# A change to a kernel

A Trainium2 kernel in raw Bass. Each change is traced through the code before it is run; then its result is given, and at the end why.

## The inputs

From the reference program:

~~~python
D_MODEL = 1024
BATCH = 1
SEQ = 1024
DEPTH = 1
DEC_BATCH = 8
DEC_SEQ = 8
PAST_LEN = 1024
PAGE_SIZE = 128
N_MIXERS = 4
GROUP_WIDTH = D_MODEL // N_MIXERS
GROUP_HEADS = 4
HEAD_DIM = GROUP_WIDTH // GROUP_HEADS
HG_DK = HEAD_DIM
HG_DV = HEAD_DIM
GLA_DK = HEAD_DIM // 2
GLA_DV = HEAD_DIM
GLA_GATE_RANK = 16
GLA_GATE_NORM = 16.0
GLA_CHUNK = 32
RW_DECAY_RANK = 32
RW_A_RANK = 32
RW_GATE_RANK = 64
RW_PROJ = 3 * GROUP_WIDTH + RW_DECAY_RANK + RW_A_RANK + RW_GATE_RANK
RW_GN_EPS = 64e-5
SB_BLOCK = 128
SB_BIAS_INIT = -6.0
D_FF = 4 * D_MODEL
RMS_EPS = 1e-6
IN_WIDTHS = (GROUP_WIDTH, GROUP_WIDTH, GROUP_WIDTH, GROUP_WIDTH,
             RW_PROJ,
             GROUP_WIDTH, GROUP_WIDTH, GROUP_WIDTH,
             GROUP_HEADS * GLA_DK, GROUP_HEADS * GLA_DK, GROUP_WIDTH, GLA_GATE_RANK, GROUP_WIDTH)
IN_COLS = sum(IN_WIDTHS)
F32 = jnp.float32
kernel_name = 'hymba_style_hgrn2_rwkv7_stickbreak_gla_step'
~~~

The reference program's inputs, by name, type and shape:

~~~text
x_prompt: float32 [1, 1024, 1024]
x_sample: float32 [8, 8, 1024]
cache_sb_k: float32 [1, 80, 128, 4, 64]
cache_sb_v: float32 [1, 80, 128, 4, 64]
page_table: int32 [8, 8]
state_hgrn: float32 [1, 8, 4, 64, 64]
state_rwkv: float32 [1, 8, 4, 64, 64]
state_rwkv_shift: float32 [1, 8, 896]
state_gla: float32 [1, 8, 4, 32, 64]
norm_mix_pre: float32 [1, 1024]
norm_mix_post: float32 [1, 1024]
norm_ffn_pre: float32 [1, 1024]
norm_ffn_post: float32 [1, 1024]
w_in: float32 [1, 1024, 3472]
w_out: float32 [1, 1024, 1024]
w_up: float32 [1, 1024, 4096]
w_down: float32 [1, 4096, 1024]
hg_lb: float32 [1, 256]
hg_norm: float32 [1, 64]
rw_mu: float32 [1, 896]
rw_w0: float32 [1, 256]
rw_w2: float32 [1, 32, 256]
rw_a0: float32 [1, 256]
rw_a2: float32 [1, 32, 256]
rw_g2: float32 [1, 64, 256]
rw_k_k: float32 [1, 256]
rw_k_a: float32 [1, 256]
rw_r_k: float32 [1, 4, 64]
rw_ln_w: float32 [1, 256]
rw_ln_b: float32 [1, 256]
sb_bias: float32 [1, 4]
gla_a2: float32 [1, 16, 128]
gla_a_b: float32 [1, 128]
gla_norm: float32 [1, 64]
~~~

## The kernel

This version passes the check below. Parts that the changes do not touch are left out, as marked.

~~~python
import itertools
import math
from contextlib import ExitStack
import concourse.bass as bass
from concourse import mybir
F32 = mybir.dt.float32
F32R = mybir.dt.float32r
BF16 = mybir.dt.bfloat16
U32 = mybir.dt.uint32
I32 = mybir.dt.int32
ALU = mybir.AluOpType
ACT = mybir.ActivationFunctionType
AX = mybir.AxisListType.X
P = 128
D = 1024
T = 1024
NB, NS = 8, 8
SMP = NB * NS
TOK = T + SMP
KD = D // P
NT = T // P + 1
FF = 4 * D
H, HD = 4, 64
GW = H * HD
# ... lines 25 to 53 left out
def build(nc, A, O):
# ... lines 55 to 57 left out
    with ctx:
        sems = {}
        def S(name):
            if name not in sems:
                sems[name] = ctx.enter_context(nc.semaphore(name))
            return sems[name]
        NWORDS = 53208
        with nc.sbuf_tensor("arena", [P, NWORDS], F32) as arena_tensor:
            arena = arena_tensor
        ps = ctx.enter_context(nc.psum_tensor("ps", [P, 8, 512], F32))
# ... lines 68 to 100 left out
        upper = take(P)
        upper_eq = take(P)
        upper8 = take(P)
        upper8_eq = take(P)
# ... lines 105 to 117 left out
        PR = used[0]
# ... lines 119 to 126 left out
        NR = used[0]
# ... lines 128 to 130 left out
        WR = used[0]
# ... lines 132 to 195 left out
        def make_identity(pool):
            step = chain(pool, "pool")
            step(pool.memset(ident, 0.0))
            step(pool.affine_select(out=ident, in_=ident, compare_op=ALU.not_equal, fill=1.0, base=0,
# ... lines 200 to 202 left out
        def make_constants(pool):
# ... lines 204 to 208 left out
            for lv, m in enumerate(LEVELS[3:]):
# ... lines 210 to 212 left out
                step(pool.affine_select(out=v, in_=v, compare_op=ALU.is_ge, fill=0.0, base=0,
                                        pattern=[[-2 * m, nb], [0, m]], channel_multiplier=1))
                step(pool.affine_select(out=v, in_=v, compare_op=ALU.is_ge, fill=0.0, base=m - 1,
                                        pattern=[[2 * m, nb], [0, m]], channel_multiplier=-1))
            for lv, m in enumerate(LEVELS):
# ... lines 218 to 223 left out
                step(pool.affine_select(out=v, in_=v, compare_op=ALU.is_ge, fill=0.0, base=-m,
                                        pattern=[[-2 * m, nb], [0, m]], channel_multiplier=1))
                step(pool.affine_select(out=v, in_=v, compare_op=ALU.is_ge, fill=0.0, base=2 * m - 1,
                                        pattern=[[2 * m, nb], [0, m]], channel_multiplier=-1))
                for q in range(2):
                    half = slice(64 * q, 64 * q + 64)
                    step(pool.tensor_tensor(low_half[half, lv, :], mask_tmp[half, half], ident[half, half], ALU.add))
            for q in range(2):
                half = slice(64 * q, 64 * q + 64)
# ... lines 233 to 236 left out
            step(pool.memset(upper, 1.0))
            step(pool.affine_select(out=upper, in_=upper, compare_op=ALU.is_ge, fill=0.0, base=-1,
                                    pattern=[[1, P]], channel_multiplier=-1))
            step(pool.memset(upper_eq, 1.0))
            step(pool.affine_select(out=upper_eq, in_=upper_eq, compare_op=ALU.is_ge, fill=0.0, base=0,
                                    pattern=[[1, P]], channel_multiplier=-1))
            step(pool.memset(neg_tri, -1.0))
            step(pool.affine_select(out=neg_tri, in_=neg_tri, compare_op=ALU.is_ge, fill=0.0, base=0,
# ... lines 245 to 247 left out
            step(pool.affine_select(out=neg_big, in_=neg_big, compare_op=ALU.is_ge, fill=-3.0e4, base=-1,
                                    pattern=[[1, P]], channel_multiplier=-1))
            step(pool.memset(seqmask, 1.0))
            step(pool.affine_select(out=seqmask, in_=seqmask, compare_op=ALU.is_ge, fill=0.0, base=0,
                                    pattern=[[-NS, NB]], channel_multiplier=1))
            step(pool.affine_select(out=seqmask, in_=seqmask, compare_op=ALU.is_ge, fill=0.0, base=NS - 1,
                                    pattern=[[NS, NB]], channel_multiplier=-1))
            step(pool.tensor_tensor(upper8, up_mask[:, 1, :], up_mask[:, 2, :], ALU.add))
            step(pool.tensor_tensor(upper8, upper8, up_mask[:, 3, :], ALU.add))
            step(pool.tensor_tensor(upper8_eq, upper8, ident, ALU.add))
            pool.tensor_scalar(neg_big8, upper8[:, 0:SMP], 3.0e4, -3.0e4, ALU.mult, ALU.add)\
# ... lines 259 to 280 left out
        def norm_in_vector(dve):
            def evac(i):
                r = rows(i)
                for half in range(2):
# ... lines 285 to 287 left out
                    g = gain_pre[:, 4 * half:4 * half + 4].unsqueeze(2).broadcast_to([P, 4, r])
# ... lines 289 to 346 left out
        def project_sync(sp):
            w_in = A["w_in"][0].rearrange("(k p) c -> p k c", p=P)
            for u, (name, a, cw) in enumerate(W_UNITS):
# ... lines 350 to 354 left out
        def project_tensor(pe):
            pe.wait_ge(S("hT"), 2 * NT)
            n = 0
            for u, (name, a, cw) in enumerate(T_UNITS):
# ... lines 359 to 377 left out
            for g, name in enumerate(W_GROUPS):
# ... lines 379 to 390 left out
        def project_act(act):
            act.wait_ge(S("hT"), 2 * NT)
            act.wait_ge(S("shiftT"), 1)
            for n, (name, kind, a, tg) in enumerate(JOBS):
# ... lines 395 to 424 left out
        def project_vector(dve):
# ... lines 426 to 429 left out
            for u, (name, a, cw) in enumerate(W_UNITS):
# ... lines 431 to 442 left out
        def stage_out_gpsimd(pool):
            for m, (name, i) in enumerate(NAT_JOBS):
# ... lines 445 to 475 left out
        def sb_tensor(pe):
            pe.wait_ge(S("proj_out"), len(JOBS))
            pe.wait_ge(S("consts"), 1)
            def scores(n):
# ... lines 480 to 482 left out
                for c in range(2):
                    rws = slice(64 * c, 64 * c + 64)
                    ins = pe.matmul(ps[:, 2 * (n % 3) + c, 0:w], skT[rws, pr, kt * P:kt * P + P],
                                    sqT[rws, pr, q0:q0 + w], start=True, stop=False, skip_group_check=True)
# ... lines 487 to 543 left out
        def softplus(dve, n):
# ... lines 545 to 554 left out
            if kt >= 4 * G:
                dve.wait_ge(S("sb_sp"), n + 1)
                dve.tensor_tensor(sb_sp[:, n % 3, :, 0:P], sb_sp[:, n % 3, :, 0:P],
                                  upper.unsqueeze(1).broadcast_to([P, 2, P]), ALU.mult).then_inc(S("sb_spm"), 1)
# ... lines 559 to 655 left out
        def decode_tensor(pe):
# ... lines 657 to 669 left out
            def scores(j):
# ... lines 671 to 675 left out
                else:
                    pe.wait_ge(S("d_z"), j)
                    pe.wait_ge(S("d_kT"), 4 * j)
                    for b in range(NB):
                        rws, c0 = slice(32 * (b % 4), 32 * (b % 4) + 32), b // 4 * P
                        for pr in range(2):
                            ins = pe.matmul(ps[rws, 2, c0:c0 + P], q_pad[:, pr, b, :, :], kT_page[:, b, pr, :],
# ... lines 683 to 708 left out
            def outputs(j):
# ... lines 710 to 714 left out
                else:
                    pe.wait_ge(S(f"d_v{j % 2}"), 128 * ((j + 1) // 2))
                    for b in range(NB):
                        rws, c0 = slice(32 * (b % 4), 32 * (b % 4) + 32), b // 4 * GW
                        ins = pe.matmul(ps[rws, 4, c0:c0 + GW], d_w[:, 32 * b:32 * b + 32], v_page[:, j % 2, b, :],
# ... lines 720 to 738 left out
        def decode_vector(dve):
# ... lines 740 to 744 left out
            for c in range(2):
                rws = slice(64 * c, 64 * c + 64)
                for pr in range(2):
                    dve.tensor_copy(q_pad[rws, pr, :, 2 * pr + c, :],
                                    sqT[rws, pr, T:TOK].rearrange("p (b t) -> p b t", b=NB)).then_inc(S("d_q"), 1)
            for j in range(NPG + 1):
# ... lines 751 to 757 left out
                dve.tensor_tensor(heads(d_z), heads(ps[:, 2, QC:2 * QC]),
                                  sb_bias[0:r, :].unsqueeze(2).unsqueeze(3).broadcast_to([r, H, NB, NS]), ALU.add)\
# ... lines 760 to 767 left out
                if j == 0:
                    dve.tensor_tensor(heads(d_sp[0]), heads(d_sp[0]),
                                      upper8[0:r, 0:SMP].rearrange("p (b t) -> p b t", b=NB).unsqueeze(1)
                                      .broadcast_to([r, H, NB, NS]), ALU.mult).then_inc(S("sb_spm"), 1)
# ... lines 772 to 780 left out
        def decode_act(act):
# ... lines 782 to 818 left out
            for c in range(2):
                rws = slice(64 * c, 64 * c + 64)
                for a in range(2):
                    act.activation(mixT[rws, 4 + a, T:TOK].rearrange("p (g b t) -> p g b t", g=2, b=4),
                                   ps[rws, 2, :].rearrange("p (g a b h t) -> p a h g b t", g=2, a=2, b=4, h=H)
                                   [:, a, 2 * a + c, :, :, :], ACT.Copy).then_inc(S("d_o"), 1)
        class Mixer:
# ... lines 826 to 831 left out
            def head(self, h):
                per = P // self.dk
                return h // per, slice(self.dk * (h % per), self.dk * (h % per) + self.dk)
# ... lines 835 to 864 left out
        GL = Mixer(32, gqT.unsqueeze(1), gkT.unsqueeze(1), gla_b, gla_b, 1.0 / 16.0, 6,
# ... lines 866 to 882 left out
        def la_gate_logits_tensor(pe):
            pe.wait_ge(S("sb_o"), 4)
            for tg, (t0, tw) in enumerate(EG):
# ... lines 886 to 888 left out
        def la_gate_logits_act(act):
            act.wait_ge(S("gla_logit"), 1)
            act.wait_ge(S("g_kx"), 1)
            for tg, (t0, tw) in enumerate(EG):
# ... lines 893 to 961 left out
        def la_levels(smp):
            return [(lv, m) for lv, m in enumerate(LEVELS) if not smp or m < NS]
        def la_diffs(eng, n, half, done):
            M, i, r, c0, smp = la_tile(n)
# ... lines 966 to 973 left out
            for lv, m in la_levels(smp):
                v, y, x = (la_halves(m, t) for t in (b, own_side, la_x[:, n % 3, lv, 0:M.nd * r].rearrange(
                    "p (a t) -> p a t", a=M.nd)))
                mid = v[:, :, :, 0, m - 1:m].broadcast_to([P, M.nd, r // (2 * m), m])
# ... lines 978 to 981 left out
            if half == 0:
                L = NS if smp else P
                blocks = lambda t: t.rearrange("p a (j t) -> p a j t", t=L)
                last = blocks(b)[:, :, :, L - 1:L].broadcast_to([P, M.nd, r // L, L])
# ... lines 986 to 988 left out
        def la_exp(act, n):
            M, i, r, c0, smp = la_tile(n)
# ... lines 991 to 993 left out
            lv0 = la_levels(smp)[0][0]
            for part in (slice(lv0, 7), slice(8, 9)):
                x = la_x[:, n % 3, part, 0:w]
                act.activation(x, x, ACT.Exp, scale=M.gscale)
            if smp:
# ... lines 999 to 1004 left out
        def la_times(eng, n, half, done):
            M, i, r, c0, smp = la_tile(n)
# ... lines 1007 to 1010 left out
            for lv, m in la_levels(smp):
# ... lines 1012 to 1028 left out
        def la_scores(pe, n, g):
            M, i, r, c0, smp = la_tile(n)
            for pos in range(2):
                if pos == 1 and not M.folded:
                    ins.then_inc(S("la_rows"), 1)
                    pe.wait_ge(S("la_rows"), sum(2 - la_tile(j)[4] for j in range(NT, n)) + (g if not smp else 0) + 1)
                for slot in range(4 * g, 4 * g + 4):
                    for hh, j in ((0, 0), (1, 1), (0, 1), (1, 0)):
                        h = 2 * pos + hh
                        a, rws = M.head(h)
                        half = slice(64 * j, 64 * j + 64)
                        if 64 * j >= r or slot == 0 and j == 1:
                            continue
                        if slot == 7:
                            lhs, rhs = (t[rws, a, c0:c0 + r][:, half] for t in (M.k, M.q))
                        else:
                            x = la_x[rws, n % 3, slot, a * r:(a + 1) * r]
                            lhs, rhs = x[:, half], x[:, 64:128] if slot == 0 else x[:, half]
                        ins = pe.matmul(la_bank(g, slot)[half, hh, pos, :], lhs, rhs, start=True, stop=True,
                                        skip_group_check=True)
            return ins
        def la_tensor(pe):
# ... lines 1051 to 1064 left out
            def turns(n):
# ... lines 1066 to 1071 left out
                if n < LT:
                    M, i, r, c0, smp = la_tile(n)
# ... lines 1074 to 1085 left out
            def outputs(n):
                M, i, r, c0, smp = la_tile(n)
# ... lines 1088 to 1095 left out
                heads = [(h, slice(h * HD, (h + 1) * HD)) for h in range(H)]
                if smp:
# ... lines 1098 to 1107 left out
                    for h in range(H):
                        a, rws = M.head(h)
                        kc = a * P + rws.start
                        ins = pe.matmul(ps[rws, (4, 6)[a], :], la_kn[0:r, n % 2, kc:kc + M.dk], la_vx[0:r, h, :, :],
# ... lines 1112 to 1119 left out
                for h, hc in heads:
                    for half in (slice(0, 64), slice(64, 128)):
# ... lines 1122 to 1125 left out
                for h, hc in heads:
                    a, rws = M.head(h)
                    pe.matmul(ps[rws, 6, hc], la_kn[:, n % 2, a * P + rws.start:a * P + rws.stop], v[:, hc],
# ... lines 1129 to 1134 left out
            def sample_inter(n):
                M, i, r, c0, smp = la_tile(n)
# ... lines 1137 to 1140 left out
                for pos in range(2):
                    for b in range(NB):
                        for hh in range(2):
                            a, rws = M.head(2 * pos + hh)
                            c = a * r + b * NS
                            ins = pe.matmul(ps[64 * hh:64 * hh + 64, (4, 6)[pos], b * NS:(b + 1) * NS],
                                            M.s0[rws, a, b, :], la_x[rws, n % 3, 7, c:c + NS], start=True, stop=True,
# ... lines 1148 to 1155 left out
            for n in range(LT):
                M, i, r, c0, smp = la_tile(n)
                if smp:
# ... lines 1159 to 1162 left out
                if smp and n + 1 < LT:
# ... lines 1164 to 1170 left out
        def la_mask(dve, step, n):
            M, i, r, c0, smp = la_tile(n)
            def level(slot):
                return dve.copy_predicated(la_heads(n)[0:r, :, :, 0:64],
                                           up_half[0:r, slot - 3, :].bitcast(U32).unsqueeze(1).unsqueeze(1)
                                           .broadcast_to([r, 2, 2, 64]), la_bank(slot // 4, slot)[0:r])
            if n >= 2:
                dve.wait_ge(S("la_o"), n - 1)
            if smp:
# ... lines 1180 to 1188 left out
        def la_state(dve, n):
            M, i, r, c0, smp = la_tile(n)
            if smp:
# ... lines 1192 to 1201 left out
        def la_normalise(dve, n):
            M, i, r, c0, smp = la_tile(n)
# ... lines 1204 to 1208 left out
        def la_sample_vector(dve, n):
            M, i, r, c0, smp = la_tile(n)
# ... lines 1211 to 1237 left out
        def la_gpsimd(pool):
            def gates(n):
                M, i, r, c0, smp = la_tile(n)
# ... lines 1241 to 1245 left out
                pool.tensor_tensor(per_head(la_gr[0:r, n % 2, :]), per_head(la_vg[0:r, n % LA_RING, 1, :]),
                                   la_ss[0:r, n % 2, :].unsqueeze(2).broadcast_to([r, H, HD]), ALU.mult)\
                    .then_inc(S("la_gr"), 1)
            def sample_values(n):
# ... lines 1250 to 1253 left out
                pool.tensor_tensor(la_vx[0:r], la_vg[0:r, n % LA_RING, 0, :].rearrange("p (h e) -> p h e", h=H)
                                   .unsqueeze(2).broadcast_to([r, H, NB, HD]),
                                   seqmask[0:r, :].unsqueeze(1).unsqueeze(3).broadcast_to([r, H, NB, HD]), ALU.mult)\
                    .then_inc(S("la_vexp"), 1)
            def sample_decay(n):
# ... lines 1259 to 1261 left out
                pool.tensor_tensor(M.s0, M.s0, la_gl[:, 0:M.nd * NB].rearrange("p (a b) -> p a b", a=M.nd)
                                   .unsqueeze(3).broadcast_to([P, M.nd, NB, HD]), ALU.mult)\
# ... lines 1264 to 1266 left out
            for n in range(LT):
# ... lines 1268 to 1276 left out
                if la_tile(n)[1] == NT - 2:
                    M = la_tile(n)[0]
                    pool.wait_ge(S("la_S"), n + 1)
                    for h in range(H):
                        a, rws = M.head(h)
                        pool.dma_start(M.out_p[0, 0, h], M.state[rws, h * HD:(h + 1) * HD])\
                            .then_inc(S("states_out"), 16)
            for M in MIX:
                pool.wait_ge(S("la_snew"), sum(m.nd for m in MIX[:MIX.index(M) + 1]))
                for h in range(H):
                    a, rws = M.head(h)
                    pool.dma_start(M.out_s[0, :, h].rearrange("b d e -> d b e"), M.s0[rws, a, :, :])\
                        .then_inc(S("states_out"), 16)
        def la_act(act):
            def last_decay(n):
                M, i, r, c0, smp = la_tile(n)
                if smp:
# ... lines 1294 to 1296 left out
                act.activation(la_dlast[:, n % 2, 0:M.nd].unsqueeze(2), M.b[:, :, c0 + r - 1:c0 + r], ACT.Exp,
                               scale=M.gscale).then_inc(S("la_dl"), 1)
            def direct(n):
                M, i, r, c0, smp = la_tile(n)
                if smp:
# ... lines 1302 to 1307 left out
                for slot, m in ((1, 32), (2, 16)):
                    for s0 in range(0, P, 2 * m):
                        cols = slice(s0 % 64 + m, s0 % 64 + 2 * m)
                        ins = act.activation(la_heads(n)[s0:s0 + m, :, :, cols],
                                             la_bank(0, slot)[s0:s0 + m, :, :, cols], ACT.Copy)
                ins.then_inc(S("la_attA"), 1)
            def keys(n):
                M, i, r, c0, smp = la_tile(n)
# ... lines 1316 to 1320 left out
            def squares(n):
                M, i, r, c0, smp = la_tile(n)
# ... lines 1323 to 1334 left out
            def mix_out(n):
                M, i, r, c0, smp = la_tile(n)
# ... lines 1337 to 1362 left out
        rwR, rwK, rwV = (rwP[:, ct:ct + 2, 0:TOK] for ct in (0, 2, 4))
# ... lines 1364 to 1375 left out
        rwKQ, rwEN, rwAH = at(NR, 2, TOK), at(NR + 2 * TOK, 2, TOK), at(NR + 4 * TOK, 2, TOK)
        rwLW = rwKQ
# ... lines 1378 to 1385 left out
        rw_mats = at(WR, 4, 4, H, P)
# ... lines 1387 to 1393 left out
        rw_nat = at(PR + 4096, 4, 3, GW)
# ... lines 1395 to 1403 left out
        def rw_last_rows_gpsimd(pool):
            pool.tensor_copy(rw_sh9[:, :, 0:1], rwP[:, :, T:T + 1])
            smp_view = rwP[:, :, 1 + T:].rearrange("p c (b t) -> p c b t", b=NB)
            pool.tensor_copy(rw_sh9[:, :, 1:].unsqueeze(3), smp_view[:, :, :, NS:NS + 1]).then_inc(S("rw_xs"), 1)
            pool.wait_ge(S("rw_xs"), 1)
        def rw_shift_gpsimd(pool, k):
# ... lines 1410 to 1414 left out
            elif part == 1:
                step(pool.tensor_tensor(d, d, PAR["mu"][:, ct:ct + 1].broadcast_to([P, PADW - 1]), ALU.mult))
# ... lines 1417 to 1422 left out
        def rw_prep_vector(dve):
# ... lines 1424 to 1436 left out
            for a in range(2):
                dve.wait_ge(S("rw_ka"), a + 1)
                step(dve.tensor_tensor(rwK[:, a, :], rwK[:, a, :], rwEN[:, a, :], ALU.mult))
                dve.scalar_tensor_tensor(rwAH[:, a, :], rwR[:, a, :], PAR["r_k"][:, a:a + 1], rwK[:, a, :],
# ... lines 1441 to 1455 left out
            for part in (slice(0, RW_FIRST), slice(RW_FIRST, TOK)):
                for a in range(2):
                    step(dve.tensor_tensor(rwAH[:, a, part], rwT1[:, a, part], rwA[:, a, part], ALU.mult))
                    if part.start == 0:
                        dve.wait_ge(S("rw_e"), 4 + a + 1)
                    dve.scalar_tensor_tensor(rwKQ[:, a, part], rwT1[:, a, part], -1.0, rwLW[:, a, part],
                                             ALU.mult, ALU.mult).then_inc(*did("dve"))
                    dve.tensor_tensor(rwAH[:, a, part], rwAH[:, a, part], rwEN[:, a, part], ALU.mult)\
                        .then_inc(*did("dve"))
                    dve.tensor_tensor(rwK[:, a, part], rwK[:, a, part], rwEN[:, a, part], ALU.mult)\
                        .then_inc(*did("dve"))
                    ins = dve.tensor_tensor(rwR[:, a, part], rwR[:, a, part], rwB[:, a, part], ALU.mult)
# ... lines 1468 to 1479 left out
        def rw_prep_act(act):
# ... lines 1481 to 1488 left out
            for q in range(18):
                kind, a, (t0, tw) = q // 6, q % 6 // 3, TG[q % 3]
                if q == 6:
                    for c in range(2):
                        act.activation(rwT2[:, c, :], rwK[:, c, :], ACT.Square, scale=PAR["k_k"][:, c:c + 1])\
# ... lines 1494 to 1503 left out
                if q == 11:
                    act.wait_ge(S("rw_ss"), 1)
                    act.wait_ge(S("rw_gate"), 12)
                    for c in range(2):
                        act.activation(rwT1[:, c, :], rwK[:, c, :], ACT.Copy, scale=PAR["k_k"][:, c:c + 1])
# ... lines 1509 to 1526 left out
        def rw_prep_tensor(pe):
# ... lines 1528 to 1533 left out
            for q in range(30):
                kind, a, (t0, tw) = q // 6, q % 6 // 3, TG[q % 3]
                if kind == 0:
                    pe.wait_ge(S("rw_lr"), 1)
                    lhs, rhs = w2all[0:32, a * P:(a + 1) * P], rwX[0:32, t0:t0 + tw]
                elif kind == 1:
                    pe.wait_ge(S("rw_gate"), q - 5)
                    lhs, rhs = w2all[32:64, a * P:(a + 1) * P], rwX[32:64, t0:t0 + tw]
                elif kind == 2:
                    pe.wait_ge(S("rw_gate"), q - 5)
                    pe.wait_ge(S("rw_lr"), 2)
                    lhs, rhs = w2all[64:128, a * P:(a + 1) * P], rwX[64:128, t0:t0 + tw]
                elif kind == 3:
                    pe.wait_ge(S("rw_gate"), q - 5)
                    pe.wait_ge(S("rw_kk2"), a + 1)
                    lhs, rhs = headones, rwT2[:, a, t0:t0 + tw]
                else:
                    pe.wait_ge(S("rw_ss"), q - 22)
                    pe.wait_ge(S("rw_rkrk"), a + 1)
                    lhs, rhs = headones, rwAH[:, a, t0:t0 + tw]
                pe.matmul(ps[:, q % 6, 0:tw], lhs, rhs, start=True, stop=True).then_inc(S("rw_q"), 1)
# ... lines 1555 to 1561 left out
        def rw_gpsimd(pool):
# ... lines 1563 to 1572 left out
            pool.memset(rw_reset[:, T:TOK].rearrange("p (i t) -> p i t", t=NS)[:, :, 0:1], 0.0)\
                .then_inc(S("rw_m0"), 1)
            for sl in range(4):
                pool.memset(rw_mats[:, sl, :, :, :], 0.0).then_inc(S("rw_m0"), 1)
            pool.wait_ge(S("rw_m0"), 5)
            for sl in range(4):
                pool.tensor_copy(rw_mats[:, sl, 0, :, :], ident.unsqueeze(1).broadcast_to([P, H, P]))\
                    .then_inc(S("rw_m0"), 1)
            pool.wait_ge(S("rw_shout"), 1)
            pool.dma_start(O["rwkv_shift_prompt"][0], rw_shift_out[0:1, :]).then_inc(S("shift_out"), 16)
            pool.dma_start(O["rwkv_shift_sample"][0], rw_shift_out[1:1 + NB, :]).then_inc(S("shift_out"), 16)
            pool.wait_ge(S("rw_ready"), 2)
            pool.wait_ge(S("rw_m0"), 9)
            pool.memset(rw_xf[64:128, :, :, 0:64], 0.0).then_inc(S("rw_m0"), 1)
            pool.wait_ge(S("rw_m0"), 10)
            by_seq = lambda t: t.rearrange("p a (b t) -> p a b t", b=NB)
            pcs = rw_pc[:, :, NT - 1:].unsqueeze(3).broadcast_to([P, 2, NB, NS])
            for y, src in enumerate((rwAH, rwK)):
                ins = pool.tensor_tensor(by_seq(rw_ahp[:, y, :, :]), by_seq(src[:, :, T:TOK]), pcs, ALU.mult)
                ins.then_inc(S("rw_kp"), 1)
            step(pool.memset(rw_sm16, 1.0))
            step(pool.affine_select(out=rw_sm16, in_=rw_sm16, compare_op=ALU.is_ge, fill=0.0, base=0,
                                    pattern=[[-NS, 2 * NB]], channel_multiplier=1))
            step(pool.affine_select(out=rw_sm16, in_=rw_sm16, compare_op=ALU.is_ge, fill=0.0, base=NS - 1,
                                    pattern=[[NS, 2 * NB]], channel_multiplier=-1))
            for q in range(2):
                blk = slice(64 * q, 64 * q + 64)
                step(pool.tensor_copy(rw_sm[blk, :], rw_sm16[blk, NB * q:NB * q + NB]))
            pairs = whole = 0
            for item in RW_ITEMS:
                kind, n = item[0], item[1]
                sl = n % 4
                if kind == "front" or kind == "join_b" and item[2] == 1:
                    if pairs:
                        pool.wait_ge(S("rw_pair"), pairs)
                    if whole:
# ... lines 1609 to 1615 stand in the diff
                        blk = slice(64 * q, 64 * q + 64)
                        if q:
                            ins.then_inc(*did("pool"))
                            pool.wait_ge(*so_far("pool"))
                        ins = pool.tensor_tensor(rw_xt[blk, sl, :, :], rw_mats[blk, sl, 0, :, blk],
                                                 up_pair[blk, :].unsqueeze(1).broadcast_to([64, H, 64]), ALU.mult)
                    ins.then_inc(S("rw_pair"), 1)
                    if n == NT - 1:
                        pool.wait_ge(S("rw_pair"), pairs)
                        pool.wait_ge(S("rw_nat"), NT)
                        for h in range(H):
                            ins = pool.tensor_tensor(
                                rw_kx[:, h, :, :], rw_kp[:, h * HD:(h + 1) * HD].unsqueeze(1).broadcast_to([P, NB, HD]),
                                rw_sm.unsqueeze(2).broadcast_to([P, NB, HD]), ALU.mult)
                        ins.then_inc(S("rw_sx"), 1)
                elif kind == "inter":
                    pool.wait_ge(S("rw_pair"), pairs)
                    pool.wait_ge(S("rw_im"), 1)
                    for a in range(2):
                        ins = pool.tensor_tensor(rw_s0[:, a, :, :], rw_s0[:, a, :, :],
                                                 rw_pc[:, a, NT - 1:].unsqueeze(2).broadcast_to([P, NB, HD]), ALU.mult)
                    ins.then_inc(S("rw_sx"), 1)
                elif kind == "join_b" and item[2] == 1:
                    whole += 1
                    pool.wait_ge(S("rw_xx"), rw_upto("join_b", n, 1))
                    if n >= 4:
                        pool.wait_ge(S("rw_c2"), n - 3)
                    for q in range(2):
                        blk = slice(64 * q, 64 * q + 64)
                        if q:
                            ins.then_inc(*did("pool"))
                            pool.wait_ge(*so_far("pool"))
                        ins = pool.tensor_copy(rw_xf[blk, sl, :, blk], rw_xt[blk, sl, :, :])
                    ins.then_inc(S("rw_full"), 1)
            pool.wait_ge(S("rw_fin_s"), 3)
            for h in range(H):
                c, a = h % 2, h // 2
                pool.dma_start(O["rwkv_prompt"][0, 0, h],
                               rw_stmp[64 * c:64 * c + 64, a * P + 64 * c:a * P + 64 * c + 64])\
                    .then_inc(S("states_out"), 16)
            pool.wait_ge(S("rw_fin_s"), 2)
            for h in range(H):
                a, c = h // 2, h % 2
                pool.dma_start(O["rwkv_sample"][0, :, h, :, :].rearrange("b v k -> v b k"),
                               rw_so[64 * a:64 * a + 64, :, 64 * c:64 * c + 64]).then_inc(S("rw_states_out"), 16)
        def rw_schedule():
            items = []
            pairs = [(0, 1), (2, 3), (4, 5), (6, 7), (NT - 1,)]
            for p, pair in enumerate(pairs):
# ... lines 1665 to 1671 stand in the diff
                    items += [("join_b", n, lv) for n in pair if lv != 6]
                    if len(fill) > 6 or len(pair) == 1:
                        items += [fill.pop(0)] if fill else []
                if len(pair) == 2:
                    items += fill
            m = NT - 1
            items.insert(items.index(("join_a", 1, 6)) + 1, ("inter", m))
            items.insert(items.index(("join_b", m, 5)) + 1, ("keep", m))
            items += [("rhs", m), ("solve", m), ("out", m - 1), ("snew", m), ("turn", m - 1), ("out", m), ("fin", m),
                      ("turn", m)]
            assert fill == [("out", m - 1), ("turn", m - 1)]
            return items
        RW_ITEMS = rw_schedule()
        def rw_upto(kind, *key):
            last = max(j for j, it in enumerate(RW_ITEMS) if it[0] == kind and it[1:1 + len(key)] == key)
            return sum(it[0] == kind for it in RW_ITEMS[:last + 1])
        def rw_last_level(n):
            return 4 if n == NT - 1 else 0
        def rw_before(kind, at_item):
            return sum(it[0] == kind for it in RW_ITEMS[:RW_ITEMS.index(at_item)])
        def rw_tensor(pe):
            for item in RW_ITEMS:
                kind, n = item[0], item[1]
                r, c0 = rows(n), n * P
                cols = slice(c0, c0 + r)
                sl, e = n % 4, n % 2
                nat = rw_nat[0:r, sl, :, :]
                if kind == "front":
                    if n == 0:
# ... lines 1701 to 1717 stand in the diff
                                               src[:, a, cols], ident)
                    if n == NT - 1:
                        pe.wait_ge(S("rw_kp"), 2)
                        for a in range(2):
                            ac = slice(a * P, (a + 1) * P)
                            kc = slice(GW + a * P, GW + (a + 1) * P)
                            pe.matmul(ps[0:64, 5, kc], rw_ahp[:, 0, a, :], ident, start=False, stop=True,
                                      skip_group_check=True)
                            pe.matmul(ps[64:128, 5, kc], rw_ahp[:, 1, a, :], ident, start=(a == 0), stop=True,
                                      skip_group_check=True)
                            ins = pe.matmul(ps[64:128, 4, ac], rwV[:, a, cols], ident, start=(a == 0), stop=True,
                                            skip_group_check=True)
                    ins.then_inc(S("rw_np"), 1)
                elif kind == "inter":
                    pe.wait_ge(S("rw_s0"), 1)
                    for ty, src in enumerate((rwKQ, rwR)):
                        for a in range(2):
                            for b in range(NB):
                                for c in range(2):
                                    rws = slice(64 * c, 64 * c + 64)
                                    oc = (2 * ty + a) * SMP + b * NS
                                    ins = pe.matmul(ps[rws, 6, oc:oc + NS], rw_s0[rws, a, b, :],
                                                    src[rws, a, T + b * NS:T + (b + 1) * NS], start=True, stop=True,
                                                    skip_group_check=True)
                    ins.then_inc(S("rw_im"), 1)
                elif kind == "keep":
                    pe.wait_ge(S("rw_sx"), 1)
                    pe.wait_ge(S("rw_nat"), NT)
                    for a in range(2):
                        for b in range(NB):
                            pe.matmul(ps[64 * a:64 * a + 64, 4 + b // 4, (b % 4) * P:(b % 4 + 1) * P],
                                      rw_s0[:, a, b, :], ident, start=(b % 4 == 0), stop=False, skip_group_check=True)
                elif kind == "snew":
                    pe.wait_ge(S("rw_sx"), 2)
                    pe.wait_ge(S("rw_u"), NT)
                    for half in range(2):
                        for a in range(2):
                            bank = ps[64 * a:64 * a + 64, 4 + half, :].rearrange("p (b c k) -> p c b k", b=4, c=2)
                            for c in range(2):
                                h = 2 * a + c
                                ins = pe.matmul(bank[:, c, :, :], rw_uv[:, h * HD:(h + 1) * HD],
                                                rw_kx[:, h, 4 * half:4 * half + 4, :], start=False, stop=True,
                                                skip_group_check=True)
# ... lines 1761 to 1767 stand in the diff
                elif kind == "join_a":
# ... lines 1769 to 1775 stand in the diff
                        pe.wait_ge(S("rw_xx"), rw_upto("join_b", n, lv + 1))
                    for h in range(H):
                        hc = slice(h * 64, h * 64 + 64)
                        if lv == 0:
                            ins = pe.matmul(ps[64:128, 3 * e, hc], rw_mats[0:64, sl, 0, h, 64:128],
                                            rw_x[0:64, e, h, :], start=(h == 0), stop=True, skip_group_check=True)
                            continue
                        for q in range(r // 64):
                            blk = slice(64 * q, 64 * q + 64)
                            x = ident[blk, blk] if lv == 6 else (rw_t if lv == 5 else rw_x)[blk, e, h, :]
                            ins = pe.matmul(ps[blk, 3 * e, hc], rw_mats[blk, sl, 0, h, blk], x,
                                            start=(h == 0), stop=True, skip_group_check=True)
                    ins.then_inc(S("rw_ja"), 1)
                elif kind == "join_b":
                    lv = item[2]
                    pe.wait_ge(S("rw_t1"), rw_upto("join_a", n, lv))
                    if lv == 5:
                        pe.wait_ge(S("rw_pair"), n + 1)
                    for h in range(H):
                        hc = slice(h * 64, h * 64 + 64)
                        if lv == 0:
                            ins = pe.matmul(ps[0:64, 3 * e + 2, hc], rw_t[64:128, e, h, :], rw_xt[64:128, sl, h, :],
                                            start=(h == 0), stop=True, skip_group_check=True)
                            continue
                        if lv != rw_last_level(n):
                            for q in range(1 if lv == 1 else r // 64):
                                blk = slice(64 * q, 64 * q + 64)
                                pe.matmul(ps[blk, 3 * e + 1, hc], rw_xt[blk, sl, h, :], rw_t[blk, e, h, :],
                                          start=(h == 0), stop=True, skip_group_check=True)
                        for q in range(r // 64):
                            blk = slice(64 * q, 64 * q + 64)
                            ins = pe.matmul(ps[blk, 3 * e + 2, hc], rw_t[blk, e, h, :], rw_xt[blk, sl, h, :],
                                            start=(h == 0), stop=True, skip_group_check=True)
                    ins.then_inc(S("rw_jb"), 1)
                elif kind == "rhs":
                    pe.wait_ge(S("rw_nat"), n + 1)
# ... lines 1812 to 1817 left out
                    for a in range(2):
                        ac = slice(a * P, (a + 1) * P)
# ... lines 1820 to 1822 left out
                        else:
                            pe.matmul(ps[0:r, 6, ac], rwKQ[:, a, cols], rw_state[:, ac], start=(a == 0), stop=False,
                                      skip_group_check=True)
                    for h in range(H):
                        hc = slice(h * HD, (h + 1) * HD)
                        ins = pe.matmul(ps[0:r, 6, hc], rw_mats[0:r, sl, 1, h, 0:r], nat[:, 2, hc], start=False,
                                        stop=True, skip_group_check=True)
                    ins.then_inc(S("rw_c1"), 1)
                elif kind == "solve":
# ... lines 1832 to 1836 left out
                    for h in range(H):
                        hc, oc = slice(h * HD, (h + 1) * HD), slice(GW + h * HD, GW + (h + 1) * HD)
                        ins = pe.matmul(ps[0:r, 6, oc], inverse[0:r, sl, h, :], rw_rh[0:r, hc], start=(h == 0),
                                        stop=True, skip_group_check=True)
                    ins.then_inc(S("rw_c2"), 1)
                elif kind == "out":
# ... lines 1843 to 1846 left out
                    for a in range(2):
                        ac = slice(a * P, (a + 1) * P)
# ... lines 1849 to 1851 left out
                        else:
                            pe.matmul(ps[0:r, 7, ac], rwR[:, a, cols], rw_state[:, ac], start=(a == 0), stop=False,
                                      skip_group_check=True)
                    for h in range(H):
                        hc = slice(h * HD, (h + 1) * HD)
                        pe.matmul(ps[0:r, 7, hc], rw_mats[0:r, sl, 2, h, 0:r], u[0:r, hc], start=False,
                                  stop=False, skip_group_check=True)
                        ins = pe.matmul(ps[0:r, 7, hc], rw_mats[0:r, sl, 3, h, 0:r], nat[:, 2, hc], start=False,
                                        stop=True, skip_group_check=True)
                    for a in range(2 if n < NT - 1 else 0):
                        ac = slice(a * P, (a + 1) * P)
                        pe.matmul(ps[:, 7, GW + a * P:GW + (a + 1) * P], nat[:, 1, ac], rw_u[0:r, ac],
                                  start=False, stop=False, skip_group_check=True)
                        ins = pe.matmul(ps[:, 7, GW + a * P:GW + (a + 1) * P], nat[:, 0, ac], nat[:, 2, ac],
                                        start=False, stop=True, skip_group_check=True)
                    ins.then_inc(S("rw_c3"), 1)
                elif kind == "turn":
                    pe.wait_ge(S("rw_yn"), n + 1)
                    pe.wait_ge(S("rw_S"), min(n + 1, NT - 1))
                    for a in range(2):
                        ins = pe.transpose(ps[:, 7, a * P:a * P + r], rw_yc[0:r, a * P:(a + 1) * P],
                                           ident[0:r, 0:r])
                    ins.then_inc(S("rw_c6"), 1)
        def rw_vector(dve):
            step = chain(dve, "dve")
            dve.wait_ge(S("rw_m0"), 9)
            for item in RW_ITEMS:
                kind, n = item[0], item[1]
                r, c0 = rows(n), n * P
                cols = slice(c0, c0 + r)
                sl, e = n % 4, n % 2
                if kind == "front":
                    smp = n == NT - 1
                    if n >= 4:
                        dve.wait_ge(S("rw_c3"), n - 3)
                    if smp:
# ... lines 1888 to 1900 stand in the diff
                    heads = lambda t: t[:, 0:GW].rearrange("p (h t) -> p h t", h=H)
                    if lv == 0:
                        dve.tensor_copy(rw_t[64:128, e, :, :], heads(ps[64:128, 3 * e, :])).then_inc(S("rw_t1"), 1)
                    else:
                        dve.tensor_tensor(rw_t[0:r, e, :, :], heads(ps[0:r, 3 * e, :]),
                                          low_half[0:r, lv, :].unsqueeze(1).broadcast_to([r, H, 64]), ALU.mult)\
                            .then_inc(S("rw_t1"), 1)
                elif kind == "out":
                    dve.wait_ge(S("rw_c3"), n + 1)
                    y = ps[0:r, 7, 0:GW].rearrange("p (h e) -> p h e", h=H)
                    if n < NT - 1:
                        step(dve.tensor_tensor(rw_stmp, rw_state, ps[:, 7, GW:2 * GW], ALU.add))
                        for a in range(2):
                            ac = slice(a * P, (a + 1) * P)
                            ins = dve.scalar_tensor_tensor(rw_state[:, ac], rw_stmp[:, ac], rw_pc[:, a, n:n + 1],
                                                           headones, ALU.mult, ALU.mult)
                        ins.then_inc(S("rw_S"), 1)
                    rw_norm(dve, step, n, r, y)
                elif kind == "turn":
                    rw_mix(dve, step, n, r, cols)
        def rw_norm(dve, step, n, r, y):
            step(dve.tensor_reduce(rw_ms[0:r, 0, :], y, AX, ALU.add))
            if n >= 1:
                dve.wait_ge(S("rw_c6"), n)
            yc = rw_yc[0:r, :].rearrange("p (h e) -> p h e", h=H)
            dve.scalar_tensor_tensor(yc, rw_ms[0:r, 0, :].unsqueeze(2).broadcast_to([r, H, HD]), -1.0 / HD, y,
                                     ALU.mult, ALU.add).then_inc(S("rw_yc"), 1)
            dve.wait_ge(S("rw_ysq"), n + 1)
            dve.tensor_reduce(rw_ms[0:r, 1, :], rw_sq[0:r, :].rearrange("p (h e) -> p h e", h=H), AX,
                              ALU.add).then_inc(S("rw_var"), 1)
            dve.wait_ge(S("rw_yrs"), n + 1)
            dve.tensor_tensor(yc, yc, rw_ms[0:r, 1, :].unsqueeze(2).broadcast_to([r, H, HD]), ALU.mult)\
                .then_inc(S("rw_yn"), 1)
        def rw_mix(dve, step, n, r, cols):
            dve.wait_ge(S("rw_mz"), n + 1)
            z = rw_mz.rearrange("p (a t) -> p a t", a=2)[:, :, 0:r]
            step(dve.tensor_tensor(z, z, rw_bonus[:, :, cols], ALU.add))
            dve.tensor_tensor(mixT[:, 2:4, cols], z, mixT[:, 2:4, cols], ALU.mult).then_inc(S("rw_done"), 1)
# ... lines 1939 to 1954 left out
        def rw_act(act):
# ... lines 1956 to 1959 left out
            for item in RW_ITEMS:
                kind, n = item[0], item[1]
                r = rows(n)
                sl, e = n % 4, n % 2
                if kind == "front":
# ... lines 1965 to 1967 left out
                    act.activation(rw_nat[0:r, sl, 0:2, :],
# ... lines 1969 to 1973 left out
                    act.activation(rw_nat[0:r, sl, 2, :], ps[0:r, 5, 0:GW], ACT.Copy).then_inc(S("rw_nat"), 1)
# ... lines 1975 to 1986 left out
                elif kind == "join_b":
# ... lines 1988 to 1990 left out
                    if lv == 0:
                        act.activation(rw_xf[0:64, sl, :, 64:128], heads(ps[0:64, 3 * e + 2, :]), ACT.Copy)\
# ... lines 1993 to 1997 left out
                    act.activation(rw_xt[0:r, sl, :, :], heads(ps[0:r, 3 * e + 2, :]), ACT.Copy)\
# ... lines 1999 to 2134 left out
        def out_vector(dve):
            def evac(i):
                r = rows(i)
                for half in range(2):
                    dve.wait_ge(S("xT"), 2 * NT + 2 * i + half + 1)
                    src = ps[:, 4 + half, :].rearrange("p (k t) -> p k t", k=4)[:, :, 0:r]
                    g = gain_ffn[:, 4 * half:4 * half + 4].unsqueeze(2).broadcast_to([P, 4, r])
# ... lines 2142 to 2169 left out
        def mlp_tensor(pe):
            def chunk(c, first):
                for q, (ft, tg) in enumerate(UP_TILES):
# ... lines 2173 to 2182 left out
                for pos, i in enumerate(DN_ORDER):
# ... lines 2184 to 2189 left out
                    for half in range(2):
                        cols = slice(half * 512, half * 512 + 512)
                        out = ps[:, 2 + 2 * (pos % 3) + half, :]
                        for k in range(FT):
                            if i == NT - 1:
                                both = u_split[:, k, T:T + 2 * SMP]
                                pe.matmul(out, both, dn_hi[:, k, cols], start=(k == 0), stop=False)
                                ins = pe.matmul(out, both, dn_lo[:, k, cols], start=False, stop=(k == FT - 1))
                            else:
                                x_hi, x_lo = (t[:, k, i * P:(i + 1) * P] for t in (u_hi, u_lo))
                                ins = three(pe, out, x_hi, x_lo, dn_hi[:, k, cols], dn_lo[:, k, cols], k == 0,
# ... lines 2201 to 2213 left out
        def mlp_act(act):
# ... lines 2215 to 2217 left out
            def chunk(c, first):
# ... lines 2219 to 2226 left out
                for q, (ft, tg) in enumerate(UP_TILES):
# ... lines 2228 to 2249 left out
        def mlp_vector(dve):
# ... lines 2251 to 2255 left out
            def low_u(c):
                for q, (ft, tg) in enumerate(UP_TILES):
# ... lines 2258 to 2398 left out
~~~

## The check

Each version is built for the chip and then run in the instruction-level simulator with its race detector on. The run must end, and the outputs must be finite and agree with the reference within bounds. A version can fail by a data race, a semaphore race, a deadlock, NaN or inf, wrong values, a read of memory that it has not written, or a refusal by the build. The simulator fills memory that was never written with NaN and refuses most reads of bytes that still belong to an earlier tile.

## Change 1, to the kernel above

~~~diff
--- before.py
+++ after.py
@@ -1609,7 +1609,7 @@
                         pool.wait_ge(S("rw_full"), whole)
                 if kind == "front":
                     pairs += 1
-                    pool.wait_ge(S("rw_mats"), n + 1)
+                    pool.wait_ge(S("rw_mats"), 2 * n + 2)
                     if n >= 4:
                         pool.wait_ge(S("rw_c2"), n - 3)
                     for q in range(rows(n) // 64):
@@ -1665,7 +1665,11 @@
                 prev = pairs[p - 1] if p else ()
                 fill = [(k, prev[j]) for k, j in (("rhs", 0), ("solve", 0), ("out", 0), ("rhs", 1), ("turn", 0),
                                                   ("solve", 1), ("out", 1), ("turn", 1))] if p else []
-                items += [("front", n) for n in pair]
+                items += [("front", pair[0])]
+                if len(pair) == 2:
+                    items += [fill.pop(0)] if fill else []
+                    items += [("front", pair[1])]
+                    items += [fill.pop(0)] if fill else []
                 for lv in range(6, -1, -1) if len(pair) == 2 else (6, 5, 4):
                     items += [("join_a", n, lv) for n in pair]
                     items += [fill.pop(0)] if fill else []
@@ -1701,17 +1705,21 @@
                         pe.wait_ge(S("rw_ready"), 1)
                     else:
                         pe.wait_ge(S("rw_ready"), 2)
-                        pe.wait_ge(S("rw_mats"), n)
-                        pe.wait_ge(S("rw_nat"), n)
                         if rw_before("join_b", item):
                             pe.wait_ge(S("rw_xx"), rw_before("join_b", item))
-                    for a in range(2):
-                        for ty, (lhs, rhs) in enumerate(((rwAH, rwKQ), (rwK, rwKQ), (rwAH, rwR), (rwK, rwR))):
-                            for c in range(2):
-                                rws = slice(64 * c, 64 * c + 64)
-                                ins = pe.matmul(ps[0:r, 2 * a + c, ty * P:ty * P + r], lhs[rws, a, cols],
-                                                rhs[rws, a, cols], start=True, stop=True, skip_group_check=True)
-                    ins.then_inc(S("rw_mp"), 1)
+                    for y, rhs in enumerate((rwKQ, rwR)):
+                        if n >= 1:
+                            pe.wait_ge(S("rw_mats"), 2 * (n - 1) + y + 1)
+                        for a in range(2):
+                            for ty, lhs in enumerate((rwAH, rwK)):
+                                for c in range(2):
+                                    rws = slice(64 * c, 64 * c + 64)
+                                    oc = (2 * a + ty) * P
+                                    ins = pe.matmul(ps[0:r, 2 * y + c, oc:oc + r], lhs[rws, a, cols],
+                                                    rhs[rws, a, cols], start=True, stop=True, skip_group_check=True)
+                        ins.then_inc(S("rw_mp"), 1)
+                    if n >= 1:
+                        pe.wait_ge(S("rw_nat"), n)
                     for y, src in enumerate((rwK, rwAH, rwV)):
                         for a in range(2):
                             ins = pe.transpose(ps[0:r, 4 + y // 2, (y % 2) * GW + a * P:(y % 2) * GW + (a + 1) * P],
@@ -1761,7 +1769,7 @@
                         ins.then_inc(S("rw_sn"), 1)
                 elif kind == "fin":
                     pe.wait_ge(S("rw_S"), NT - 1)
-                    pe.wait_ge(S("rw_mats"), NT)
+                    pe.wait_ge(S("rw_mats"), 2 * NT)
                     for a in range(2):
                         ins = pe.transpose(ps[:, 3, a * P:(a + 1) * P], rw_state[:, a * P:(a + 1) * P], ident)
                     ins.then_inc(S("rw_sn"), 1)
@@ -1769,7 +1777,7 @@
                     lv = item[2]
                     if lv == 6:
                         pe.wait_ge(S("rw_nat"), min(NT, (n // 2) * 2 + 2))
-                        pe.wait_ge(S("rw_mats"), min(NT, (n // 2) * 2 + 2))
+                        pe.wait_ge(S("rw_mats"), 2 * min(NT, (n // 2) * 2 + 2))
                     elif lv == 5:
                         pe.wait_ge(S("rw_t1"), rw_upto("join_a", n, 6))
                     else:
@@ -1888,13 +1896,17 @@
                         step(dve.memset(rw_mats[0:r, sl, :, :, 0:r], 0.0))
                         step(dve.tensor_copy(rw_mats[0:r, sl, 0, :, 0:r],
                                              ident[0:r, 0:r].unsqueeze(1).broadcast_to([r, H, r])))
-                    dve.wait_ge(S("rw_mp"), n + 1)
-                    for ty in range(4):
-                        mask = ((upper8 if smp else upper) if ty < 2 else (upper8_eq if smp else upper_eq))
-                        ins = dve.copy_predicated(rw_mats[0:r, sl, ty, :, 0:r],
-                                                  mask[0:r, 0:r].bitcast(U32).unsqueeze(1).broadcast_to([r, H, r]),
-                                                  ps[0:r, 0:H, ty * P:ty * P + r])
-                    ins.then_inc(S("rw_mats"), 1)
+                    for y in range(2):
+                        dve.wait_ge(S("rw_mp"), 2 * n + y + 1)
+                        mask = ((upper8 if smp else upper) if y == 0 else (upper8_eq if smp else upper_eq))
+                        for ty in range(2):
+                            ins = dve.copy_predicated(rw_mats[0:r, sl, 2 * y + ty, :, 0:r]
+                                                      .rearrange("p (a c) t -> p a c t", c=2),
+                                                      mask[0:r, 0:r].bitcast(U32).unsqueeze(1).unsqueeze(1)
+                                                      .broadcast_to([r, 2, 2, r]),
+                                                      ps[0:r, 2 * y:2 * y + 2, :].rearrange(
+                                                          "p c (a y t) -> p y a c t", a=2, y=2)[:, ty, :, :, 0:r])
+                        ins.then_inc(S("rw_mats"), 1)
                 elif kind == "join_a":
                     lv = item[2]
                     dve.wait_ge(S("rw_ja"), rw_upto("join_a", n, lv))
~~~

### Trace

1. Hunks in order.
 - Pool, `front`: the wait on `rw_mats` goes from `n + 1` to `2 * n + 2`.
 - Schedule: for pairs of two, one `fill` item is put after each `front`.
 - PE, `front`: the score matmuls are regrouped by `y` (rwKQ, rwR). They go to banks `2 * y + c` at columns `(2 * a + ty) * P`, with an `rw_mp` increment per `y`. The `rw_mats` wait becomes per `y`, and the `rw_nat` wait moves to just before the transposes into banks 4 and 5.
 - PE, `fin` and `join_a` level 6: thresholds on `rw_mats` are doubled.
 - DVE, `front`: two waits on `rw_mp`, two `copy_predicated` per `y` reading two banks, and two `rw_mats` increments per tile.

2. Schedule by hand. For p=0, `fill` is empty: front 0, front 1, then joins. For p=1 it holds 8 entries: front 2, rhs 0, front 3, solve 0, leaving 6. At level 6 a pop leaves 5, so `len(fill) > 6` never holds; levels 5 to 1 pop the other five, level 0 pops none, and `items += fill` adds nothing. For p=4 the pair is `(8,)`, so neither new pop runs. Levels 6, 5 and 4 pop two each, leaving out 7 and turn 7, and `assert fill == [("out", m - 1), ("turn", m - 1)]` holds. `items.index(("join_a", 1, 6))` and `("join_b", m, 5)` still exist. No item is lost or doubled.

3. Column and type mapping. The old type index was 0 AH·KQ, 1 K·KQ, 2 AH·R, 3 K·R. New `2 * y + ty`: y=0 gives AH·KQ and K·KQ, y=1 gives AH·R and K·R. That is the same order. The masks agree: `ty < 2` used `upper`, now `y == 0` does.

4. Does the DVE read what PE wrote? PE writes head h=2a+c to bank 2y+c, columns a·256 + ty·128. DVE takes `"p c (a y t) -> p y a c t", a=2, y=2` and index `ty`, which is column a·256 + ty·128 in bank 2y+c. The destination splits H as `(a c)`, so h=2a+c. For a=1, c=0, ty=1, y=1: bank 2, column 384, to type 3, head 2. They agree. For n=8, r=64 and `0:r` cuts both sides equally.

5. Is the new operand legal? Each side has shape `[r, 2, 2, r]`: a partition dim and three free dims, with only one tensor in PSUM as data. `la_mask` in this kernel already issues `copy_predicated` with a `[r, 2, 2, 64]` mask. The read crosses two banks through steps in the free dims, within partitions. The partition step is untouched.

6. Row tiles. `rws` starts at 0 or 64, so c selects a row tile. The Trainium skill's PSUM page says that two TensorE writes from different row tiles into one bank collide. Do they share one here? Bank is `2 * y + c`: c=0 only reaches banks 0 and 2, c=1 only banks 1 and 3. No collision. Every matmul has `start=True, stop=True`, so clearing a whole bank's written-bits harms no open group; the other columns keep their data.

7. Semaphore counts. `rw_mp` after tile n, group y: 2n+y+1, and the DVE waits exactly `2 * n + y + 1`. `rw_mats` after tile n, group y: 2n+y+1.
 - First trip, n=0: PE does not wait on `rw_mats`; y=0 gives `rw_mp`=1, DVE copies, `rw_mats`=1.
 - n=1: y=0 waits for 1, so banks 0 and 1 of tile 0 have been read; y=1 waits for 2, banks 2 and 3 read.
 - n=5: y=0 waits 9, y=1 waits 10; tile 4's groups give exactly 9 and 10.
 - n=8: waits 15 and 16; total 18 = `2 * NT`, which `fin` waits for.

8. Bank overlap while pipelined. While DVE reads banks 0 and 1, PE writes 2 and 3, and then 4 and 5. PE returns to banks 0 and 1 only after the increment on the second copy of y=0. The first copy has no increment of its own; the Trainium skill calls the VectorE queue strict FIFO, and the increment is on the later copy. That order was also relied on by the former run of four copies with one increment.

9. Joins against fronts. Joins use banks 3e to 3e+2, thus 0 to 5. Front 2 waits `rw_xx` for all `join_b` before it, ahead of any write. Bank 3e was read before each `join_b`, by the `rw_t1` wait. Between front 2 and front 3 only rhs 0 stands, on bank 6. In the other direction, join_a 2 at level 6 waits 2·min(9, 4)=8, tile 3's last group, and `rw_nat` 4. For n=8: 2·min(9, 10)=18. Closed.

10. The moved `rw_nat` wait. Does anything before it touch banks 4 or 5? The score matmuls only write 0 to 3. `pe.wait_ge(S("rw_nat"), n)` stands directly before the transposes, for n>=1. For n=0 there was no such wait before either. Bank 4 and 5 writes stay ordered.

11. Is rhs 0 too early now? It formerly followed join_a at level 6, whose waits concerned tiles 2 and 3. Of tile 0, rhs 0 needs two things: `rw_nat` n+1 is waited for explicitly, and `rw_mats` slot 0 was covered by `join_a` 0 at level 6, which waits 4. Solve's wait lines are left out; formerly it came directly after rhs with nothing between them, so the join waits for tiles 2 and 3 were all it could have borrowed, and those do not cover pool's `rw_full` copy of tile 0. Front 2 still carries the `rw_xx` wait ahead of it.

12. Deadlock. PE: front 2, rhs 0, front 3, solve 0. DVE front 2 needs `rw_mp` 5 and 6, both from PE front 2. PE front 3 needs `rw_mats` 5 then 6, from DVE front 2, and `rw_nat` 3 from front 2's evacuation. Middle: DVE front 5 needs `rw_c3` 2, out 1, issued in p=1. Pool front 5 needs `rw_c2` 2, solve 1, also p=1, and `rw_mats` 12, tile 5's last. Last: DVE front 8 needs `rw_c3` 5, out 4, in p=3. None of these waits points forward in the item order.

13. Slot reuse. Tile n overwrites slot n%4 of `rw_mats` after `rw_c3` n-3; that line is unchanged. Pool's read in `front` now waits for 2n+2, both groups, so it cannot see a half-filled tile.

14. Leftover users of the old counts. Printed users of `rw_mats` and `rw_mp` are all updated. A wait in lines 1812 to 1817, 1832 to 1836 or 1843 to 1846 cannot be seen; an old `n + 1` there would be met too early, yet the PE already waited for the full pair in `join_a`.

15. Weighing. No fault was found. The riskiest new access is PE writing banks 0 and 1 of tile n while tile n-1's second half is still being copied; `pe.wait_ge(S("rw_mats"), 2 * (n - 1) + y + 1)` closes it. The forecast is a pass, with the unseen rhs, solve and out waits as the remaining doubt.

Verdict before the run: it passes the check (chance of passing: 89 in 100).

### Result

The version passed the check. It also gave the right result on a Trainium2 chip.

## Why change 1 passed

A near version failed with a data race:

~~~text
RaceCondition: Single-core race (core 0)
READ(arena) without proper synchronization with prior op WRITE(arena) which is DVE instruction #722, but this READ is only synchronized with DVE instructions through #721.
Prior Instruction I-14543 : DVE CopyPredicated wait:S[rw_mp]>=3 out=[dt.float32@arena_set+45143:[[53208, 128], [1, 512]]] in=[dt.uint32@arena_set+1764:[[53208, 128], [0, 2], [0, 2], [1, 128]], dt.float32@ps_set:[[4096, 128], [256, 2], [512, 2], [1, 128]]] 
[cut]
~~~

From that version to this one:

~~~diff
--- before.py
+++ after.py
@@ -1610,5 +1610,5 @@
                 if kind == "front":
                     pairs += 1
-                    pool.wait_ge(S("rw_mats"), n + 1)
+                    pool.wait_ge(S("rw_mats"), 2 * n + 2)
                     if n >= 4:
                         pool.wait_ge(S("rw_c2"), n - 3)
~~~

The easiest break is the Pool's `front` read of `rw_mats[blk, sl, 0, :, blk]`. DVE now increments `rw_mats` twice per tile, once after each `y` group, so tile n's counts are 2n+1 and 2n+2. `pool.wait_ge(S("rw_mats"), 2 * n + 2)` waits for both groups. By the code, type 0 is written in group y=0.

The near version kept `n + 1`. At n=0 that is 1, and the y=0 group has written type 0. At n=1 it is 2, which tile 0's two increments already meet. Nothing then orders the Pool behind tile 1's copies.

The message fits. The writer waits `S[rw_mp]>=3` = 2·1+0+1, so it is tile 1, y=0. Its mask is followed by a PSUM input at the start of `ps_set` with steps 256 and 512, so it is ty=0, and its output is one 512-word type. The reader is cut off; it is likely the Pool `tensor_tensor` into `rw_xt` at n=1. In the kernel before the change, one increment per tile made `n + 1` exact.

The deciding rule is the increment count in the code, shown by the message. The PE side keeps matching counts through `2 * (n - 1) + y + 1`. The near version on a chip: not run.

The trace in hindsight. Step 13 decided the near version's place: the Pool "waits for 2n+2, both groups". Step 12 has the same count, `rw_mats` 12 at n=5. Neither tried the old `n + 1` at n=1. Step 15 instead named PE's reuse of banks 0 and 1 as the riskiest access; step 7's counts do close that one. Steps 11 and 14 rested on left-out wait lines of rhs, solve and out. The pass settles those for the simulator on these inputs, and the chip gave the right result in its run.

To carry over. When a producer's one increment per tile is split into two, recompute every waiter's threshold on every engine, and test the second trip, where an old n+1 is already met by the first tile's two increments.
